# A change to a kernel

A Trainium2 kernel in raw Bass. Each change is traced through the code before it is run; then its result is given, and at the end why.

## The inputs

From the reference program:

~~~python
D_MODEL = 1024
BATCH = 1
SEQ = 256
DEPTH = 2
MLA_HEADS = 6
MLA_NOPE = 64
MLA_ROPE = 32
MLA_V = 64
MLA_Q_RANK = 256
MLA_KV_RANK = 128
MLA_WIDTH = MLA_HEADS * MLA_V
LRU_WIDTH = 384
LRU_BLOCKS = 6
LRU_BLOCK = LRU_WIDTH // LRU_BLOCKS
LRU_C = 8.0
CONV_WIDTH = 4
CONV_PAD = (1, 2)
SWA_Q_HEADS = 4
SWA_KV_HEADS = 2
SWA_HEAD_DIM = 64
SWA_WINDOW = 128
SWA_WIDTH = SWA_Q_HEADS * SWA_HEAD_DIM
MIX_WIDTH = MLA_WIDTH + LRU_WIDTH + SWA_WIDTH
BLOCK_Q = 128
ROPE_THETA = 10000.0
EPS = 1e-6
NEG_BIG = -1e30
IN_SPLITS = (MLA_Q_RANK, MLA_KV_RANK, MLA_ROPE,
             SWA_WIDTH, SWA_KV_HEADS * SWA_HEAD_DIM, SWA_KV_HEADS * SWA_HEAD_DIM,
             LRU_WIDTH, LRU_WIDTH)
IN_WIDTH = 1696
PEER_HEADS = 8
PEER_NKEYS = 128
PEER_EXPERTS = PEER_NKEYS * PEER_NKEYS
PEER_DKEY = 256
PEER_TOPK = 16
PEER_CHUNK = 128
kernel_name = 'hybrid_mla_rglru_swa_peer_encoder'
~~~

The reference program's inputs, by name, type and shape:

~~~text
x: float32 [1, 256, 1024]
positions: int32 [1, 256]
norm_mix: float32 [2, 1024]
w_in: float32 [2, 1024, 1696]
q_norm: float32 [2, 256]
w_uq: float32 [2, 256, 576]
kv_norm: float32 [2, 128]
w_ukv: float32 [2, 128, 768]
conv_w: float32 [2, 4, 384]
conv_b: float32 [2, 384]
lru_wa: float32 [2, 2, 6, 64, 64]
lru_ba: float32 [2, 2, 6, 64]
lru_wx: float32 [2, 2, 6, 64, 64]
lru_bx: float32 [2, 2, 6, 64]
lru_lambda: float32 [2, 2, 384]
swa_sink: float32 [2, 4]
grp_norm: float32 [2, 1024]
w_out: float32 [2, 1024, 1024]
norm_ffn: float32 [2, 1024]
peer_wq: float32 [2, 1024, 2048]
peer_subkeys: float32 [2, 2, 128, 128]
peer_u: float32 [2, 16384, 1024]
peer_v: float32 [2, 16384, 1024]
norm_final: float32 [1024]
~~~

## The kernel

This version passes the check below. Parts that the changes do not touch are left out, as marked.

~~~python
from contextlib import ExitStack
import numpy as np
import concourse.bass as bass
from concourse import mybir
EPS = 1e-6
NEG_BIG = -1e30
P = 128
D = 1024
DC = D // P
SEQ = 256
NT = SEQ // P
DEPTH = 2
H_MLA, NOPE, ROPE, V_MLA = 6, 64, 32, 64
QK = NOPE + ROPE
Q_RANK, KV_RANK = 256, 128
MLA_W = H_MLA * V_MLA
LRU_W = 384
LC = LRU_W // P
LRU_C = 8.0
HALO = 3
H_SWA, KV_SWA, HD = 4, 2, 64
SWA_W = H_SWA * HD
WINDOW = 128
IN_A = Q_RANK + KV_RANK + ROPE + SWA_W + 2 * KV_SWA * HD
IN_W = IN_A + 2 * LRU_W
# ... lines 26 to 29 left out
NK = 128
TOP = 16
SLOTS = PH * TOP
GT = 8
HK = NK // 2
# ... lines 35 to 47 left out
C_ID, C_IOTA, C_INV, C_MASK = 0, 128, 256, 304
C_EPS = C_MASK + NT * SEQ
C_W = C_EPS + 1
NF = HD // 2 + ROPE // 2
V_NMIX, V_NFFN, V_QN, V_KVN, V_GRP = 0, 8, 16, 18, 19
# ... lines 53 to 59 stand in the diff
            return ctx.enter_context(nc.semaphore(name))
        base_byte = -(-nc.sbuf_base // 32) * 32
        ctx.enter_context(nc.sbuf_tensor("arena", [P, 53200], F32))
        def at(name, word, shape, dt=F32):
            return nc.alloc_sbuf_tensor_at(name, shape, dt, offset=base_byte + 4 * word)
        const = at("const", 0, [P, C_W])
        cos = at("cos", 824, [P, NT, NF])
        sin = at("sin", 920, [P, NT, NF])
        vec = at("vec", 1016, [P, V_W])
        skT = at("skT", 1080, [P, 2, NK])
        stat = at("stat", 1336, [P, 256])
        x = at("x", 1600, [P, NT, D])
        xT = at("xT", 3648, [P, DC, SEQ])
        mixT = at("mixT", 5696, [P, DC, SEQ])
        ARENA_A = 7744
        ARENA_B = ARENA_A + 32768
        win_a = at("win_a", ARENA_A, [P, DC, IN_A])
        win_b = at("win_b", ARENA_A + DC * IN_A, [P, DC, 2 * LRU_W])
        wq = at("wq", ARENA_A, [P, 2 * PH, DC, P])
        wout = at("wout", ARENA_A + 16384, [P, DC, D])
        wuq = at("wuq", ARENA_A + 24576, [P, 2, H_MLA * QK])
        wukv = at("wukv", ARENA_A + 25728, [P, H_MLA * (NOPE + V_MLA)])
        wlru = at("wlru", ARENA_A + 26496, [P, 12, P])
        xs = at("xs", ARENA_A + 28032, [P, NT, D])
        ropeA = at("ropeA", ARENA_A + 28032, [P, 384])
        ropeB = at("ropeB", ARENA_A + 28032 + 384, [P, 384])
        ones = at("ones", ARENA_A + 32384, [P, P])
# ... lines 87 to 93 stand in the diff
        lr = at("lr", ARENA_A + 1552, [P, 2, LC, SEQ])
        li = at("li", ARENA_A + 3088, [P, 2, LC, SEQ])
        la = at("la", ARENA_A + 4624, [P, 2, LC, SEQ])
        lt = at("lt", ARENA_A + 6160, [P, 2, LC, SEQ])
        proj = at("proj", ARENA_B, [P, NT, IN_A])
# ... lines 99 to 110 left out
        ROUTE = ARENA_B + 8192
        qT = at("qT", ROUTE, [P, 2, SEQ])
        tmp = at("tmp", ROUTE + 512, [P, SEQ])
        top_v = at("top_v", ROUTE + 768, [P, NT, PH, 2, TOP])
        top_i = at("top_i", ROUTE + 1280, [P, NT, PH, 2, TOP], U32)
        top_f = at("top_f", ROUTE + 1792, [P, NT, PH, 2, TOP])
        sc = at("sc", ROUTE + 2304, [P, NT, PH, TOP])
        cand = at("cand", ROUTE + 2560, [P, 2, NT, TOP, TOP])
# ... lines 119 to 129 stand in the diff
        ident = const[:, C_ID:C_ID + P]
        iota = const[:, C_IOTA:C_IOTA + NK]
        eps = const[:, C_EPS:C_EPS + 1]
        ang = at("ang", ARENA_B, [P, 5, NT, NF])
        posi = at("posi", ARENA_B + 600, [P, NT], I32)
        posf = at("posf", ARENA_B + 608, [P, NT])
        norm_fb = at("norm_fb", ARENA_A, [P, D])
        s_const, s_pos, s_x, s_vec, s_win_a, s_win_b, s_wuq, s_wukv, s_lru, s_wout, s_wq1, s_wq0, s_sk = (
# ... lines 138 to 143 stand in the diff
        ang_ready, trig = sem("ang_ready"), sem("trig")
        x_ready, rms_ready, xs_ready, xT_ps, xT_ready = (
            sem(n) for n in ("x_ready", "rms_ready", "xs_ready", "xT_ps", "xT_ready"))
        proj_ps, proj_a, proj_d, lru_ps, lx_ready, lg_ready = (
            sem(n) for n in ("proj_ps", "proj_a", "proj_d", "lru_ps", "lx_ready", "lg_ready"))
        c_rms, cn_ready, cT_ps, cT_ready, q_ps, kv_ps, q_nope, q_rope, kv_a, k_rope, s_rope = (
            sem(n) for n in ("c_rms", "cn_ready", "cT_ps", "cT_ready", "q_ps", "kv_ps", "q_nope", "q_rope",
                             "kv_a", "k_rope", "s_rope"))
        qk_ps, qk_ready, sT_ps, sT_ready = (sem(n) for n in ("qk_ps", "qk_ready", "sT_ps", "sT_ready"))
        lam_u, lam_ready, xc_ready, gates_ps, gates_ready, a_ready, t_ready, bq_ready, b_root = (
            sem(n) for n in ("lam_u", "lam_ready", "xc_ready", "gates_ps", "gates_ready", "a_ready",
                             "t_ready", "bq_ready", "b_root"))
        osq_ready, osum_ps, orms = sem("osq_ready"), sem("osum_ps"), sem("orms")
        sc_ps, negm, p_ready, pt_ps, pt_ready, o_ps, o_done = (
            sem(n) for n in ("sc_ps", "negm", "p_ready", "pt_ps", "pt_ready", "o_ps", "o_done"))
        o_rms, on_ready, oT_ps, mix_a, mix_d, out_ps, x_mid = (
            sem(n) for n in ("o_rms", "on_ready", "oT_ps", "mix_a", "mix_d", "out_ps", "x_mid"))
        ph_q, ph_qT, ph_s, top1, cand_ready, top2, ge_in, ge_out, eg_ready, egT_ps, egT_ready = (
            sem(n) for n in ("ph_q", "ph_qT", "ph_s", "top1", "cand_ready", "top2", "ge_in", "ge_out",
                             "eg_ready", "egT_ps", "egT_ready"))
        xhi_ready, xlo_ready, one_eq, one_j_ready, one_i_ready, gate_ps, gate_ready = (
            sem(n) for n in ("xhi_ready", "xlo_ready", "one_eq", "one_j_ready", "one_i_ready", "gate_ps", "gate_ready"))
        hi_done, lo_done, blk_done, gelu_done, pf_done, p_hi, p_lo = (
            sem(n) for n in ("hi_done", "lo_done", "blk_done", "gelu_done", "pf_done", "p_hi", "p_lo"))
        def q0(lay, half):
            return (2 * lay + half) * 2 * HK
# ... lines 170 to 175 stand in the diff
            c = j % LC
            return bank[4 + 2 * (j // LC) + c // 2][:, (c % 2) * SEQ:(c % 2 + 1) * SEQ]
        def mix_bank(j):
            b, w = (j // 2, j % 2) if j < 3 else (2, j - 3)
            return bank[b][:, w * SEQ:(w + 1) * SEQ]
        block = ctx.enter_context(nc.Block())
        @block.sync
        def _(sp):
            sp.dma_start(x[:], x_in).then_inc(s_x, 16)
            sp.dma_start(const[:], const_in).then_inc(s_const, 16)
            sp.dma_start(posi[:], pos_in).then_inc(s_pos, 16)
            for lay in range(DEPTH):
                if lay == 0:
                    sp.dma_start(vec[:], vec_in[lay]).then_inc(s_vec, 16)
                    for c in range(DC):
                        sp.dma_start(win_a[:, c], w_in[lay, :, c * IN_A:(c + 1) * IN_A]).then_inc(s_win_a, 16)
                    sp.dma_start(win_b[:], w_in[lay, :, DC * IN_A:]).then_inc(s_win_b, 16)
                else:
                    sp.wait_ge(p_lo, halves(lay, 0) * HK // 2)
# ... lines 195 to 207 left out
                sp.dma_start(x_spill, x[:]).then_inc(s_spill, 16)
                for s in range(RAWS):
                    sp.dma_start(raw[:, s], peer_u[lay, s]).then_inc(ld_raw[s], 16)
                for half in range(2):
                    for table, run in ((peer_u, 0), (peer_v, HK)):
                        first = 1 if half == 0 and run == 0 else 0
                        def turn(m):
                            for s in range(RAWS):
# ... lines 216 to 236 stand in the diff
            sp.wait_ge(pf_done, 2 * DEPTH * TURNS)
            sp.dma_start(norm_fb[:], norm_f.partition_broadcast(P)).then_inc(s_nf, 16)
            sp.wait_ge(final, NT)
            sp.dma_start(out, xs[:]).then_inc(s_out, 16)
            sp.wait_ge(s_out, 16)
        @block.tensor
        def _(pe):
            mm = nc.tensor.matmul
            tr = nc.tensor.transpose
            def transpose_x(o_):
                pe.wait_ge(xs_ready, 2 * (o_ + 1))
                for c in range(DC):
# ... lines 249 to 254 left out
            for lay in range(DEPTH):
                transpose_x(2 * lay)
                pe.wait_ge(s_win_a, 16 * DC * (lay + 1))
# ... lines 258 to 265 left out
                pe.wait_ge(s_win_b, 16 * (lay + 1))
# ... lines 267 to 411 left out
                def u_block(s, q, g, wait_gelu=True):
                    pe.wait_ge(hi_done, q + 1)
                    if wait_gelu:
                        pe.wait_ge(gelu_done, g - 1)
                    u_ = hl[s % 2][:].rearrange("p w (c e) -> p w c e", c=DC)
                    for c in range(DC):
                        for xh in (x_hi, x_lo):
                            mm(bank[4 + s % 2][:, 0:SEQ], u_[:, 0, c, :], xh[:, c, :],
                               start=c == 0 and xh is x_hi, stop=False)
                    pe.wait_ge(lo_done, q + 1)
                    for c in range(DC):
                        last = mm(bank[4 + s % 2][:, 0:SEQ], u_[:, 1, c, :], x_hi[:, c, :], start=False,
                                  stop=c == DC - 1)
                    last.then_inc(blk_done, 1)
# ... lines 426 to 437 stand in the diff
                        pe.wait_ge(p_lo, pair + 1)
                    for ph, vh in ((0, 0), (1, 0), (0, 1)):
                        if vh:
                            pe.wait_ge(lo_done, q + 1)
                        for n in range(NT):
                            for w in range(2):
                                t0 = (s % 2) * SEQ + n * P
                                last = mm(bank[2 * n + w][:], p_hl[:, s // 2, ph, t0:t0 + P],
                                          hl[s % 2][:, vh, w * 512:(w + 1) * 512], start=first and ph == vh,
                                          stop=last_block and vh == 1)
                    last.then_inc(blk_done, 1)
# ... lines 449 to 458 stand in the diff
                        pe.wait_ge(eg_ready, lay + 1)
                        for w in range(3):
                            for n in range(NT):
# ... lines 462 to 475 stand in the diff
                    with pe.Fori(1, TURNS - 1) as m:
                        for s in range(4):
                            v_block(s, m * 4 + (V + s), m * 2 + (R + s // 2))
                    for s in range(4):
                        v_block(s, V + HK - 4 + s, R + HK // 2 - 2 + s // 2, last_block=half == 1 and s == 3)
        @block.scalar
        def _(act):
            af = nc.scalar.activation
            def rms(o_):
                act.wait_ge(x_ready, 4 * (o_ + 1))
                for n in range(NT):
                    af(xs[:, n, :], x[:, n, :], ACT.Square, accum_out=stat[:, n:n + 1])
                act.drain()
                af(stat[:, 2:4], stat[:, 0:2], ACT.Sqrt, bias=eps, scale=1.0 / D).then_inc(rms_ready, 1)
            def copy_xT(o_, gain):
                for b in (0, 2):
                    act.wait_ge(xT_ps, 4 * o_ + b + 1)
                    for c in (2 * b, 2 * b + 1):
                        af(xT[:, c, :], bank[4 + b][:, (c % 2) * SEQ:(c % 2 + 1) * SEQ], ACT.Copy,
                           scale=vec[:, gain + c:gain + c + 1]).then_inc(xT_ready, 1)
            act.wait_ge(s_const, 16)
            act.wait_ge(ang_ready, 1)
            af(sin[:], ang[:, 1], ACT.Sin).then_inc(trig, 1)
            af(cos[:], ang[:, 2], ACT.Sin).then_inc(trig, 1)
            for lay in range(DEPTH):
                rms(2 * lay)
                act.wait_ge(s_vec, 16 * (lay + 1))
                af(stat[:, 16:22], vec[:, V_LAM:V_LAM + 6], ACT.Abs)
                act.drain()
                af(stat[:, 16:22], stat[:, 16:22], ACT.Exp, scale=-1.0).then_inc(lam_u, 1)
                copy_xT(2 * lay, V_NMIX)
                HALF = IN_A // 2
                for half in range(2):
                    act.wait_ge(proj_ps, 4 * lay + half + 1)
                    af(proj[:, 0, half * HALF:(half + 1) * HALF], bank[half][:, 0:HALF],
                       ACT.Copy).then_inc(proj_a, 1)
# ... lines 512 to 519 left out
                af(stat[:, 10:12], stat[:, 6:8], ACT.Sqrt, bias=eps, scale=1.0 / KV_RANK).then_inc(c_rms, 1)
                for c in range(LC):
                    j = LC + c
                    act.wait_ge(lru_ps, 6 * (lay + 1))
                    af(lg[:, c, :], lru_bank(j), ACT.Gelu).then_inc(lg_ready, 1)
                act.wait_ge(cT_ps, lay + 1)
                for j in range(3):
                    g = V_QN + j if j < 2 else V_KVN
                    af(cT[:, j, :], bank[j // 2][:, (j % 2) * SEQ:(j % 2 + 1) * SEQ], ACT.Copy,
                       scale=vec[:, g:g + 1]).then_inc(cT_ready, 1)
                for n in range(NT):
                    for half in range(2):
                        act.wait_ge(q_ps, 4 * lay + 2 * n + half + 1)
                        b = bank[2 * n + half][:, 0:3 * QK].rearrange("p (h d) -> p h d", h=3)
                        af(qb[:, n, 3 * half:3 * half + 3, 0:NOPE], b[:, :, 0:NOPE], ACT.Copy).then_inc(q_nope, 1)
                for n in range(NT):
                    for half in range(2):
# ... lines 537 to 539 left out
                        af(vb[:, n, 3 * half:3 * half + 3, :], b[:, :, NOPE:], ACT.Copy).then_inc(kv_a, 1)
                for h in range(H_MLA):
                    act.wait_ge(qk_ps, H_MLA * lay + h + 1)
                    af(qkT[0:QK, h, :], bank[h % 4][0:QK, :], ACT.Copy).then_inc(qk_ready, 1)
                for g in range(12):
                    d, kind, c = g // 6, (g // 3) % 2, g % 3
                    act.wait_ge(gates_ps, 12 * lay + 2 * (g // 2) + 2)
                    v0 = (V_BX if kind else V_BA) + 3 * d + c
                    af((li if kind else lr)[:, d, c, :], bank[4 + (g // 2) % 2][:, (g % 2) * SEQ:(g % 2 + 1) * SEQ],
                       ACT.Sigmoid, bias=vec[:, v0:v0 + 1]).then_inc(gates_ready, 1)
# ... lines 550 to 558 left out
                for h in range(NH):
# ... lines 560 to 562 left out
                    for n in range(NT):
                        src = bank[h % 2] if h < H_MLA else sw
# ... lines 565 to 573 left out
                    if h == 6:
                        act.wait_ge(bq_ready, lay + 1)
                        af(lr[:], lr[:], ACT.Sqrt, scale=2.0).then_inc(b_root, 1)
# ... lines 577 to 583 left out
                af(stat[:, 170:172], stat[:, 166:168], ACT.Sqrt, bias=eps, scale=1.0 / SWA_W).then_inc(o_rms, 1)
                act.wait_ge(osum_ps, lay + 1)
                af(lt[:, 1, 0, :], bank[4][:, 0:SEQ], ACT.Sqrt, bias=eps, scale=1.0 / LRU_W).then_inc(orms, 1)
                act.wait_ge(oT_ps, lay + 1)
                for j in range(3):
                    af(mixT[:, j, :], mix_bank(j), ACT.Copy,
                       scale=vec[:, V_GRP + j:V_GRP + j + 1]).then_inc(mix_a, 1)
                rms(2 * lay + 1)
                copy_xT(2 * lay + 1, V_NFFN)
                def split_hi(s, q, ld):
                    act.wait_ge(ld_raw[s], ld)
                    if type(q) is not int or q > 1:
                        act.wait_ge(blk_done, q - 1)
                    af(hl[s % 2][:, 0], raw[:, s], ACT.Copy).then_inc(hi_done, 1)
                def hi_at(s, Q, m=None):
                    if m is None:
                        split_hi(s, Q + s, 4 * Q + 16)
                    else:
                        split_hi(s, m * 4 + (Q + s), m * 16 + (4 * Q + 16))
# ... lines 603 to 613 stand in the diff
                    af(p_hl[:, s, 0], act_g[:, bass.ds(i * SEQ, 2 * SEQ)], ACT.Copy).then_inc(p_hi, 1)
                Q = q0(lay, 0)
                hi_at(0, Q)
                hi_at(1, Q)
                for i in range(2 * PH):
                    act.wait_ge(ph_q, 16 * lay + i + 1)
                    if i >= 2:
# ... lines 621 to 627 stand in the diff
                        if s > 1:
                            activate(s, Q + s - 2, s - 2)
# ... lines 630 to 636 stand in the diff
                    if half == 0:
# ... lines 638 to 659 stand in the diff
                        if s % 2:
                            split_p((s + 1) // 2 % 2, V + s - 1, s + 1, F + 1 + (s + 1) // 4)
                    with act.Fori(1, TURNS - 1) as m:
                        for s in range(4):
                            hi_at(s, V, m)
                            if s % 2:
                                split_p((s + 1) // 2 % 2, m * 4 + (V + s - 1), m * 4 + (s + 1),
                                        m + (F + 1 + (s + 1) // 4))
                    for s in range(4):
                        hi_at(s, V + HK - 4)
                        if s == 1:
                            split_p(1, V + HK - 4, HK - 2, F + TURNS)
            rms(2 * DEPTH)
        @block.vector
        def _(dve):
            v = nc.vector
            cp, tt, ts, stt = v.tensor_copy, v.tensor_tensor, v.tensor_scalar, v.scalar_tensor_tensor
            def scale_x(o_):
# ... lines 678 to 680 left out
                for n in range(NT):
                    ts(xs[:, n, :], x[:, n, :], stat[:, 2 + n:3 + n], None, ALU.mult).then_inc(xs_ready, 1)
            def copy_xT(o_, gain):
                for b in (1, 3):
                    dve.wait_ge(xT_ps, 4 * o_ + b + 1)
                    for c in (2 * b, 2 * b + 1):
                        ts(xT[:, c, :], bank[4 + b][:, (c % 2) * SEQ:(c % 2 + 1) * SEQ],
                           vec[:, gain + c:gain + c + 1], None, ALU.mult).then_inc(xT_ready, 1)
# ... lines 689 to 709 left out
            for w, quarter in ((1, 0.0), (2, 0.25)):
# ... lines 711 to 714 left out
                src = ang[:, 0]
                for part in (TWO_PI_1, TWO_PI_2, TWO_PI_3):
                    stt(ang[:, w], ang[:, 3], -part, src, ALU.mult, ALU.add)
                    src = ang[:, w]
# ... lines 719 to 726 left out
            for lay in range(DEPTH):
# ... lines 728 to 748 left out
                ts(n8, s8, -1.0, None, ALU.mult).then_inc(lam_ready, 1)
# ... lines 750 to 769 left out
                for n in range(NT):
                    src = proj[:, n, SQ0:SV0].rearrange("p (h w d) -> p h w d", h=6, w=2)
                    rotate(src[:, :, 0], src[:, :, 1], src, n, 6, HD // 2).then_inc(s_rope, 1)
                for n in range(NT):
                    src = proj[:, n, KR0:KR0 + ROPE].rearrange("p (h w d) -> p h w d", h=1, w=2)
                    rotate(src[:, :, 0], src[:, :, 1], src, n, 1, ROPE // 2)
                    cp(kb[:, n, :, NOPE:], proj[:, n, KR0:KR0 + ROPE].unsqueeze(1)
                       .broadcast_to([P, H_MLA, ROPE])).then_inc(k_rope, 1)
                for n in range(NT):
                    for half in range(2):
                        dve.wait_ge(q_nope, 4 * lay + 2 * n + half + 1)
                        src = (bank[2 * n + half][:, 0:3 * QK].rearrange("p (h d) -> p h d", h=3)[:, :, NOPE:]
# ... lines 782 to 785 left out
                for k in range(HALO + 1):
                    for c in range(LC):
                        w_ = vec[:, V_CW + LC * k + c:V_CW + LC * k + c + 1]
                        src = lxp[:, c, k:k + SEQ]
# ... lines 790 to 800 left out
                def row_max(h):
# ... lines 802 to 804 left out
                    if h < H_MLA:
                        v.reduce_max(mx, bank[h % 2][:].rearrange("p (n k) -> p n k", n=NT), AX.X)
                        dve.drain()
                        ts(nm, mx, -QK ** -0.5, None, ALU.mult).then_inc(negm, 1)
                    else:
# ... lines 810 to 816 left out
                        ts(nm, mx, vec[:, g:g + 1], -1.0, ALU.max, ALU.mult).then_inc(negm, 1)
# ... lines 818 to 836 left out
                def lru_gain():
# ... lines 838 to 842 left out
                    tt(flat(lr), flat(lr), flat(lt), ALU.mult).then_inc(bq_ready, 1)
# ... lines 844 to 854 left out
                def lru_out():
# ... lines 856 to 860 left out
                    tt(lt[:, 0].rearrange("p c t -> p (c t)"), f[0], f[0], ALU.mult).then_inc(osq_ready, 1)
# ... lines 862 to 886 left out
                for c in range(LC):
                    stt(mixT[:, 3 + c, :], lr[:, 0, c, :], vec[:, V_GRP + 3 + c:V_GRP + 4 + c], lt[:, 1, 0, :],
                        ALU.mult, ALU.mult).then_inc(mix_d, 1)
                dve.wait_ge(oT_ps, lay + 1)
                for j in (3, 4):
                    ts(mixT[:, 3 + j, :], mix_bank(j),
                       vec[:, V_GRP + 3 + j:V_GRP + 4 + j], None, ALU.mult).then_inc(mix_d, 1)
# ... lines 894 to 903 left out
                def split_lo(s, q):
                    dve.wait_ge(hi_done, q + 1)
                    tt(hl[s % 2][:, 1], raw[:, s], hl[s % 2][:, 0], ALU.subtract).then_inc(lo_done, 1)
# ... lines 907 to 932 left out
                Q = q0(lay, 0)
                for i in range(PH):
                    top_keys(2 * i)
                    if i == 1:
                        split_lo(0, Q)
                        split_lo(1, Q + 1)
                    if i == PH - 1:
                        dve.wait_ge(ph_q, 16 * (lay + 1))
                        tt(parts[2], parts[1], parts[0], ALU.subtract).then_inc(xlo_ready, 1)
# ... lines 942 to 944 left out
                split_lo(2, Q + 2)
                top_pairs(PH - 1)
                split_lo(3, Q + 3)
                dve.drain()
                s3 = sc[:].rearrange("p n h s -> p (n h) s")
                big = stat[:, 208:224]
                cp(big, s3[:, :, 0])
                dve.drain()
# ... lines 953 to 958 stand in the diff
                cp(cf[:].rearrange("p w n h s -> p (w n h s)"), ca[:].rearrange("p w n h s -> p (w n h s)"))
                cp(top_f[:].rearrange("p n h w s -> p (n h w s)"), top_i[:].rearrange("p n h w s -> p (n h w s)"))
                dve.drain()
                shape = [P, NT, TOP, TOP]
                i16 = const[:, C_IOTA:C_IOTA + TOP].unsqueeze(1).unsqueeze(1).broadcast_to(shape)
                def decode(h):
                    dve.drain()
                    for w in range(2):
                        c_ = cf[:, w, :, bass.ds(h, 1), :].rearrange("p n a s -> p n (a s)")
                        tt(hot[:, w], c_.unsqueeze(3).broadcast_to(shape), i16, ALU.is_equal)
                    dve.drain()
                    for w in range(2):
                        f_ = top_f[:, :, bass.ds(h, 1), w, :].rearrange("p n a s -> p n (a s)")
                        tt(hot[:, w], hot[:, w], f_.unsqueeze(2).broadcast_to(shape), ALU.mult)
# ... lines 973 to 1002 stand in the diff
                                decode(m)
                    if half == 0:
                        dve.drain()
                        dve.wait_ge(ge_out, lay + 1)
                        gs = stat[:, 176:192]
                        v.reduce_sum(gs, s3, AX.X)
                        dve.drain()
                        v.reciprocal(gs, gs)
                        dve.drain()
                        tt(eg[:, 2].rearrange("p n h s -> p (n h) s"), s3,
# ... lines 1013 to 1047 stand in the diff
                            split_p(1, R + HK // 2 - 1, HK - 2)
                dve.wait_ge(blk_done, q0(lay + 1, 0))
                dve.wait_ge(s_back, 16 * (lay + 1))
                for n in range(NT):
                    for half in range(2):
                        w = slice(half * 512, (half + 1) * 512)
                        tt(x[:, n, w], x_back[:, n, w], bank[2 * n + half][:], ALU.add)
                dve.drain()
                v.memset(stat[:, 12:13], 0.0).then_inc(x_ready, 4)
            scale_x(2 * DEPTH)
            dve.wait_ge(s_nf, 16)
            dve.drain()
            for n in range(NT):
                tt(xs[:, n, :], xs[:, n, :], norm_fb[:], ALU.mult).then_inc(final, 1)
        @block.gpsimd
        def _(pool):
            for lay in range(DEPTH):
                if lay:
                    pool.wait_ge(p_lo, halves(lay, 0) * HK // 2)
                nc.gpsimd.memset(wlru[:], 0.0).then_inc(zeroed, 1)
                nc.gpsimd.memset(ones[:], 1.0).then_inc(ones_ready, 1)
                for i in range(PH):
# ... lines 1070 to 1073 left out
                    for n in range(NT):
                        last = nc.gpsimd.tensor_tensor(
                            cand[:, i % 2, n], top_v[:, n, h, 0].unsqueeze(2).broadcast_to([P, TOP, TOP]),
                            top_v[:, n, h, 1].unsqueeze(1).broadcast_to([P, TOP, TOP]), ALU.add)
                    last.then_inc(cand_ready, 1)
                def times_gate(s, g, t0):
# ... lines 1080 to 1093 stand in the diff
    a = {k: np.asarray(v) for k, v in inputs.items()}
    L = DEPTH
    def chunks(w, parts):
        return w.reshape(L, parts, P, -1).transpose(0, 2, 1, 3)
    def columns(v_):
        return v_.reshape(L, -1, P).transpose(0, 2, 1)
    const = np.zeros((P, C_W), np.float32)
    const[:, C_ID:C_ID + P] = np.eye(P)
    const[:, C_IOTA:C_IOTA + NK] = np.arange(NK)
    const[:, C_INV:C_INV + HD // 2] = 10000.0 ** (-np.arange(0, HD, 2, dtype=np.float32) / HD)
    const[:, C_INV + HD // 2:C_INV + NF] = 10000.0 ** (-np.arange(0, ROPE, 2, dtype=np.float32) / ROPE)
    query = np.arange(SEQ).reshape(NT, P, 1)
    far = np.abs(query - np.arange(SEQ)) > WINDOW
    const[:, C_MASK:C_MASK + NT * SEQ] = np.where(far, NEG_BIG, 0.0).transpose(1, 0, 2).reshape(P, -1)
    const[:, C_EPS] = EPS
    vec = np.concatenate(
# ... lines 1110 to 1115 left out
    gates = np.stack([a["lru_wa"], a["lru_wx"]], axis=2).reshape(L, 2, 2, LC, 2, 64, 64)
    gates = gates.transpose(0, 4, 5, 1, 2, 3, 6).reshape(L, P, 12, 64)
    wq = a["peer_wq"].reshape(L, DC, P, 2 * PH, P).transpose(0, 2, 3, 1, 4)
    sub = a["peer_subkeys"].transpose(0, 3, 1, 2)
    pu = a["peer_u"].reshape(L, NK, NK, DC, P).transpose(0, 1, 4, 3, 2).reshape(L, NK, P, D)
    arrays = {
        "x": a["x"].reshape(NT, P, D).transpose(1, 0, 2), "pos": a["positions"].reshape(NT, P).T,
        "const": const, "vec": vec, "w_in": win,
        "w_uq": chunks(a["w_uq"], 2), "w_ukv": a["w_ukv"], "w_lru": gates, "w_out": chunks(a["w_out"], DC),
        "w_q": wq, "sub_k": sub, "peer_u": pu, "peer_v": a["peer_v"].reshape(L, NK, P, D),
        "norm_f": a["norm_final"]}
    arrays = {k + "_dram": np.ascontiguousarray(v_) for k, v_ in arrays.items()}
    nc = _bacc.Bacc("TRN2", target_bir_lowering=False, num_devices=1)
    args = [nc.dram_tensor(k, v_.shape, mybir.dt.from_np(v_.dtype), kind="ExternalInput").ap()
# ... lines 1130 to 1136 stand in the diff
~~~

## The check

Each version is built for the chip and then run in the instruction-level simulator with its race detector on. The run must end, and the outputs must be finite and agree with the reference within bounds. A version can fail by a data race, a semaphore race, a deadlock, NaN or inf, wrong values, a read of memory that it has not written, or a refusal by the build. The simulator fills memory that was never written with NaN and refuses most reads of bytes that still belong to an earlier tile.

## Change 1, to the kernel above

~~~diff
--- before.py
+++ after.py
@@ -53,7 +53,7 @@
 V_CW, V_CB, V_BA, V_BX, V_LAM, V_SINK = 27, 39, 42, 48, 54, 60
 V_W = 64
 def encoder(nc, x_in, pos_in, const_in, vec_in, w_in, w_uq, w_ukv, w_lru, w_out, w_q, sub_k,
-            peer_u, peer_v, norm_f, x_spill, out):
+            peer_u, peer_v, norm_f, x_spill, gates_dram, out):
     ctx = ExitStack()
     with ctx:
         def sem(name):
@@ -87,7 +87,7 @@
         qb = at("qb", ARENA_A + 30080, [P, NT, H_MLA, QK])
         kb = at("kb", ARENA_A + 31232, [P, NT, H_MLA, QK])
         hot = at("hot", ARENA_A, [P, 2, NT, TOP, TOP])
-        gates = at("gates", ARENA_A, [P, HK * SEQ])
+        gates = at("gates", ARENA_A, [P, SEQ * HK])
         act_g = at("act_g", ARENA_A + HK * SEQ, [P, HK * SEQ])
         lxp = at("lxp", ARENA_A, [P, LC, SEQ + HALO])
         xc = at("xc", ARENA_A + 784, [P, LC, SEQ])
@@ -119,11 +119,12 @@
         ci = at("ci", ROUTE + 3584, [P, NT, PH, TOP], U32)
         egT = at("egT", ROUTE + 3728, [P, 3, SEQ])
         one_j = at("one_j", ROUTE, [P, 2, GT, NK])
-        one_i = at("one_i", ROUTE + 2048, [P, 2, GT, HK])
+        gate_out = at("gate_out", ROUTE + 2048, [P, 2, GT * HK])
         p_hl = at("p_hl", ROUTE, [P, 2, 2, 2 * SEQ], F32R)
         ca = at("ca", 1600, [P, 2, NT, PH, TOP], U32)
         cf = at("cf", 2112, [P, 2, NT, PH, TOP])
         eg = at("eg", 2624, [P, 3, NT, PH, TOP])
+        one_i = at("one_i", 1600, [P, 2, GT, NK])
         x_lo = at("x_lo", 3648, [P, DC, SEQ], F32R)
         x_hi = at("x_hi", 5696, [P, DC, SEQ], F32R)
         bank = [ctx.enter_context(nc.psum_tensor(f"bank{b}", [P, 512], F32)) for b in range(8)]
@@ -138,6 +139,7 @@
             sem("ld_" + n) for n in ("const", "pos", "x", "vec", "win_a", "win_b", "wuq", "wukv", "lru",
                                      "wout", "wq1", "wq0", "sk"))
         final = sem("final")
+        gates_out, gates_back = sem("gates_out"), sem("gates_back")
         s_nf, s_spill, s_back, s_out = sem("ld_nf"), sem("spilled"), sem("x_back"), sem("stored")
         ld_raw = [sem(f"ld_raw{s}") for s in range(RAWS)]
         zeroed, ones_ready = sem("zeroed"), sem("ones_ready")
@@ -170,6 +172,7 @@
         def halves(lay, half):
             return 2 * lay + half
         NG = SEQ // GT
+        GB = GT // 2
         U_LOW = (HK - NG) // 4
         TURNS = HK // 4
         def lru_bank(j):
@@ -216,21 +219,40 @@
                                 sp.wait_ge(lo_done, m * 4 + (q0(lay, half) + run + s - 3))
                                 sp.dma_start(raw[:, s], table[lay, bass.ds(m * 4 + (half * HK + s), 1)]
                                              .rearrange("a p e -> p (a e)")).then_inc(ld_raw[s], 16)
-                        if not (half and run) or lay + 1 == DEPTH:
+                        def gates_in(m, g):
+                            sp.dma_start(gates[:, bass.ds(m * (2 * GT * HK) + g * GT * HK, 2 * GT * HK)]
+                                         .rearrange("p (g e) -> p g e", g=2),
+                                         gates_dram[bass.ds(m * 2 + g, 2)].rearrange("g p e -> p g e")
+                                         ).then_inc(gates_back, 16)
+                        MID = TURNS // 2
+                        if half == 0 and run:
+                            with sp.Fori(0, MID) as m:
+                                turn(m)
+                            sp.wait_ge(pf_done, (halves(lay, 0) + 1) * TURNS)
+                            sp.wait_ge(gates_out, 16 * NG * (lay + 1))
+                            with sp.Fori(MID, TURNS) as m:
+                                turn(m)
+                                gates_in(m, -2 * MID)
+                        elif half and not run:
+                            with sp.Fori(0, NG // 2 - MID) as m:
+                                turn(m)
+                                gates_in(m, 2 * MID)
+                            with sp.Fori(NG // 2 - MID, TURNS) as m:
+                                turn(m)
+                        elif half and lay + 1 < DEPTH:
+                            with sp.Fori(0, TURNS - DC) as m:
+                                turn(m)
+                            sp.wait_ge(pf_done, (halves(lay, 1) + 1) * TURNS)
+                            sp.dma_start(vec[:], vec_in[lay + 1]).then_inc(s_vec, 16)
+                            with sp.Fori(TURNS - DC, TURNS) as m:
+                                turn(m)
+                                c = m - (TURNS - DC)
+                                sp.dma_start(win_a[:, bass.ds(c, 1)].rearrange("p a n -> p (a n)"),
+                                             w_in[lay + 1, :, bass.ds(c * IN_A, IN_A)]).then_inc(s_win_a, 16)
+                            sp.dma_start(win_b[:], w_in[lay + 1, :, DC * IN_A:]).then_inc(s_win_b, 16)
+                        else:
                             with sp.Fori(first, TURNS) as m:
                                 turn(m)
-                            continue
-                        with sp.Fori(0, TURNS - DC) as m:
-                            turn(m)
-                        sp.wait_ge(pf_done, halves(lay, 1) * TURNS + -(-DC * IN_A // (4 * SEQ)))
-                        sp.dma_start(vec[:], vec_in[lay + 1]).then_inc(s_vec, 16)
-                        with sp.Fori(TURNS - DC, TURNS) as m:
-                            turn(m)
-                            c = m - (TURNS - DC)
-                            sp.dma_start(win_a[:, bass.ds(c, 1)].rearrange("p a n -> p (a n)"),
-                                         w_in[lay + 1, :, bass.ds(c * IN_A, IN_A)]).then_inc(s_win_a, 16)
-                        sp.wait_ge(pf_done, halves(lay, 1) * TURNS + -(-DC * IN_W // (4 * SEQ)))
-                        sp.dma_start(win_b[:], w_in[lay + 1, :, DC * IN_A:]).then_inc(s_win_b, 16)
                 sp.wait_ge(lo_done, q0(lay + 1, 0))
                 sp.wait_ge(s_spill, 16 * (lay + 1))
                 sp.dma_start(x_back[:], x_spill).then_inc(s_back, 16)
@@ -426,12 +448,13 @@
                 def gate_group(s, g, wait_gate=True):
                     pe.wait_ge(one_i_ready, g + 1)
                     pe.wait_ge(one_j_ready, g + 1)
-                    if wait_gate:
-                        pe.wait_ge(gate_ready, g - 1)
-                    for t in range(GT):
-                        last = mm(bank[6 + s % 2][:, t * HK:(t + 1) * HK], one_j[:, s % 2, t, :],
-                                  one_i[:, s % 2, t, :], start=True, stop=True)
-                    last.then_inc(gate_ps, 1)
+                    for b in range(2):
+                        if wait_gate:
+                            pe.wait_ge(gate_ready, g * 2 + (b - 1))
+                        for t in range(GB):
+                            last = mm(bank[6 + b][:, t * NK:(t + 1) * NK], one_j[:, s % 2, b * GB + t, :],
+                                      one_i[:, s % 2, b * GB + t, :], start=True, stop=True)
+                        last.then_inc(gate_ps, 1)
                 def v_block(s, q, pair, first=False, last_block=False):
                     pe.wait_ge(hi_done, q + 1)
                     if s % 2 == 0:
@@ -449,10 +472,10 @@
                 pe.wait_ge(xhi_ready, lay + 1)
                 pe.wait_ge(xlo_ready, lay + 1)
                 for half in range(2):
-                    Q, G, H = q0(lay, half), halves(lay, half) * HK, halves(lay, half) * NG
+                    Q, G, H = q0(lay, half), halves(lay, half) * HK, lay * NG
                     for s in range(4):
                         u_block(s, Q + s, G + s, G + s > 1)
-                    with pe.Fori(1, U_LOW) as m:
+                    with pe.Fori(1, TURNS if half else U_LOW) as m:
                         for s in range(4):
                             u_block(s, m * 4 + (Q + s), m * 4 + (G + s))
                     if half == 0:
@@ -462,14 +485,13 @@
                                 last = tr(bank[6 + w // 2][:, (w % 2) * SEQ + n * P:(w % 2) * SEQ + (n + 1) * P],
                                           eg[:, w, n].rearrange("p h s -> p (h s)"), ident)
                         last.then_inc(egT_ps, 1)
-                    for s in range(4):
-                        g = G + 4 * U_LOW + s
-                        u_block(s, Q + 4 * U_LOW + s, g)
-                        gate_group(s, H + s, H + s > 1)
-                    with pe.Fori(1, NG // 4) as m:
                         for s in range(4):
-                            u_block(s, m * 4 + (Q + 4 * U_LOW + s), m * 4 + (G + 4 * U_LOW + s))
-                            gate_group(s, m * 4 + (H + s))
+                            u_block(s, Q + 4 * U_LOW + s, G + 4 * U_LOW + s)
+                            gate_group(s, H + s, H + s > 0)
+                        with pe.Fori(1, NG // 4) as m:
+                            for s in range(4):
+                                u_block(s, m * 4 + (Q + 4 * U_LOW + s), m * 4 + (G + 4 * U_LOW + s))
+                                gate_group(s, m * 4 + (H + s))
                     V, R = Q + HK, halves(lay, half) * HK // 2
                     for s in range(4):
                         v_block(s, V + s, R + s // 2, first=half == 0 and s == 0)
@@ -603,11 +625,20 @@
                 def activate(s, q, i):
                     act.wait_ge(blk_done, q + 1)
                     af(act_g[:, bass.ds(i * SEQ, SEQ)], bank[4 + s % 2][:, 0:SEQ], ACT.Gelu).then_inc(gelu_done, 1)
-                gates_v = gates[:].rearrange("p (i t) -> p t i", t=SEQ)
                 def copy_gates(s, g, t0):
-                    act.wait_ge(gate_ps, g + 1)
-                    af(gates_v[:, bass.ds(t0, GT), :], bank[6 + s % 2][:].rearrange("p (t i) -> p t i", t=GT),
-                       ACT.Copy).then_inc(gate_ready, 1)
+                    for b in range(2):
+                        act.wait_ge(gate_ps, g * 2 + (b + 1))
+                        if b == 0 and (type(g) is not int or g > 1):
+                            act.wait_ge(gates_out, g * 16 - 16)
+                        src = bank[6 + b][:].rearrange("p (t i) -> p t i", t=GB)
+                        af(gates[:, bass.ds(t0 * HK + b * GB * HK, GB * HK)].rearrange("p (t i) -> p t i", t=GB),
+                           src[:, :, 0:HK], ACT.Copy)
+                        af(gate_out[:, s % 2, b * GB * HK:(b + 1) * GB * HK].rearrange("p (t i) -> p t i", t=GB),
+                           src[:, :, HK:], ACT.Copy).then_inc(gate_ready, 1)
+                def store_gates(s, g, n):
+                    act.wait_ge(gate_ready, g * 2 + 2)
+                    nc.scalar.dma_start(gates_dram[bass.ds(n, 1)].rearrange("a p e -> p (a e)"),
+                                        gate_out[:, s % 2]).then_inc(gates_out, 16)
                 def split_p(s, pair, i, v_after):
                     act.wait_ge(pf_done, v_after)
                     act.wait_ge(blk_done, pair)
@@ -621,7 +652,7 @@
                         act.wait_ge(ph_s, 16 * lay + i - 1)
                     af(qT[:, i % 2, :], bank[i % 2][:, 0:SEQ], ACT.Copy).then_inc(ph_qT, 1)
                 for half in range(2):
-                    Q, H = q0(lay, half), halves(lay, half) * NG
+                    Q, H = q0(lay, half), lay * NG
                     for s in range(4):
                         if half or s > 1:
                             hi_at(s, Q)
@@ -630,7 +661,7 @@
                     if half == 0:
                         act.wait_ge(ge_in, lay + 1)
                         af(sc[:], sc[:], ACT.Exp).then_inc(ge_out, 1)
-                    with act.Fori(1, U_LOW) as m:
+                    with act.Fori(1, TURNS if half else U_LOW) as m:
                         for s in range(4):
                             hi_at(s, Q, m)
                             activate(s, m * 4 + (Q + s - 2), m * 4 + (s - 2))
@@ -638,22 +669,30 @@
                         act.wait_ge(egT_ps, lay + 1)
                         af(egT[:, 0:2, :].rearrange("p w t -> p (w t)"), bank[6][:], ACT.Copy)
                         af(egT[:, 2, :], bank[7][:, 0:SEQ], ACT.Copy).then_inc(egT_ready, 1)
-                    for s in range(4):
-                        hi_at(s, Q + 4 * U_LOW)
-                        activate(s, Q + 4 * U_LOW + s - 2, 4 * U_LOW + s - 2)
-                        if s > 1:
-                            copy_gates(s, H + s - 2, (s - 2) * GT)
-                    with act.Fori(1, NG // 4) as m:
                         for s in range(4):
-                            hi_at(s, Q + 4 * U_LOW, m)
-                            activate(s, m * 4 + (Q + 4 * U_LOW + s - 2), m * 4 + (4 * U_LOW + s - 2))
-                            copy_gates(s, m * 4 + (H + s - 2), m * (4 * GT) + (s - 2) * GT)
+                            hi_at(s, Q + 4 * U_LOW)
+                            if s > 2:
+                                store_gates(s - 3, H + s - 3, s - 3)
+                            activate(s, Q + 4 * U_LOW + s - 2, 4 * U_LOW + s - 2)
+                            if s > 1:
+                                copy_gates(s, H + s - 2, (s - 2) * GT)
+                        with act.Fori(1, NG // 4) as m:
+                            for s in range(4):
+                                hi_at(s, Q + 4 * U_LOW, m)
+                                store_gates(s - 3, m * 4 + (H + s - 3), m * 4 + (s - 3))
+                                activate(s, m * 4 + (Q + 4 * U_LOW + s - 2), m * 4 + (4 * U_LOW + s - 2))
+                                copy_gates(s, m * 4 + (H + s - 2), m * (4 * GT) + (s - 2) * GT)
                     V, R, F = Q + HK, halves(lay, half) * HK // 2, halves(lay, half) * TURNS
                     hi_at(0, V)
                     activate(0, Q + HK - 2, HK - 2)
-                    copy_gates(0, H + NG - 2, (NG - 2) * GT)
+                    if half == 0:
+                        store_gates(1, H + NG - 3, NG - 3)
+                        copy_gates(0, H + NG - 2, (NG - 2) * GT)
                     activate(1, Q + HK - 1, HK - 1)
-                    copy_gates(1, H + NG - 1, (NG - 1) * GT)
+                    if half == 0:
+                        store_gates(0, H + NG - 2, NG - 2)
+                        copy_gates(1, H + NG - 1, (NG - 1) * GT)
+                        store_gates(1, H + NG - 1, NG - 1)
                     split_p(0, V, 0, F + 1)
                     for s in range(1, 4):
                         hi_at(s, V)
@@ -953,6 +992,7 @@
                 tt(s3, s3, big.unsqueeze(2).broadcast_to([P, NT * PH, TOP]), ALU.subtract).then_inc(ge_in, 1)
                 cif = ci[:].rearrange("p n h s -> p (n h s)")
                 caf = ca[:].rearrange("p w n h s -> p w (n h s)")
+                dve.wait_ge(s_spill, 16 * (lay + 1))
                 ts(caf[:, 0], cif, 4, None, ALU.logical_shift_right)
                 ts(caf[:, 1], cif, TOP - 1, None, ALU.bitwise_and)
                 dve.drain()
@@ -973,30 +1013,30 @@
                     dve.drain()
                     for w in range(2):
                         v.reduce_sum(eg[:, w, :, bass.ds(h, 1), :].rearrange("p n a s -> p n (a s)"), hot[:, w], AX.X)
-                def one_hots(s, g, half, t0, wait_ps=True):
+                def one_hots(s, g, t0, wait_ps=True):
                     if wait_ps:
-                        dve.wait_ge(gate_ps, g - 1)
+                        dve.wait_ge(gate_ps, g * 2 - 2)
                     k1, k2 = (egT[:, w, bass.ds(t0, GT)].unsqueeze(2) for w in range(2))
-                    sh = [P, GT, HK]
-                    tt(one_i[:, s % 2], const[:, C_IOTA + half * HK:C_IOTA + (half + 1) * HK].unsqueeze(1)
-                       .broadcast_to(sh), k1.broadcast_to(sh), ALU.is_equal).then_inc(one_eq, 1)
                     sh = [P, GT, NK]
+                    tt(one_i[:, s % 2], iota.unsqueeze(1).broadcast_to(sh), k1.broadcast_to(sh),
+                       ALU.is_equal).then_inc(one_eq, 1)
                     tt(one_j[:, s % 2], iota.unsqueeze(1).broadcast_to(sh), k2.broadcast_to(sh),
                        ALU.is_equal).then_inc(one_j_ready, 1)
-                def weigh(m, f):
-                    w_ = bass.ds(m * (4 * SEQ), 4 * SEQ)
-                    tt(act_g[:, w_], act_g[:, w_], gates[:, w_], ALU.mult).then_inc(pf_done, 1)
+                def weigh(m):
+                    a_ = act_g[:, bass.ds(m * (4 * SEQ), 4 * SEQ)].rearrange("p (i t) -> p i t", i=4)
+                    tt(a_, a_, gates[:].rearrange("p (t i) -> p i t", i=HK)[:, bass.ds(m * 4, 4), :],
+                       ALU.mult).then_inc(pf_done, 1)
                 def split_p(s, pair, i):
                     dve.wait_ge(p_hi, pair + 1)
                     tt(p_hl[:, s, 1], act_g[:, bass.ds(i * SEQ, 2 * SEQ)], p_hl[:, s, 0],
                        ALU.subtract).then_inc(p_lo, 1)
                 decode(0)
                 for half in range(2):
-                    Q, H = q0(lay, half), halves(lay, half) * NG
+                    Q, H = q0(lay, half), lay * NG
                     if half:
                         for s in range(4):
                             split_lo(s, Q + s)
-                    with dve.Fori(1, U_LOW) as m:
+                    with dve.Fori(1, TURNS if half else U_LOW) as m:
                         for s in range(4):
                             split_lo(s, m * 4 + (Q + s))
                             if half == 0 and s == 1:
@@ -1013,35 +1053,37 @@
                            gs.unsqueeze(2).broadcast_to([P, NT * PH, TOP]), ALU.mult).then_inc(eg_ready, 1)
                         split_lo(0, Q + 4 * U_LOW)
                         dve.wait_ge(egT_ready, lay + 1)
-                    if half:
-                        dve.wait_ge(blk_done, Q)
-                    for s in range(4):
-                        if half or s:
-                            split_lo(s, Q + 4 * U_LOW + s)
-                        one_hots(s, H + s, half, s * GT, H + s > 1)
-                    with dve.Fori(1, NG // 4) as m:
                         for s in range(4):
-                            split_lo(s, m * 4 + (Q + 4 * U_LOW + s))
-                            one_hots(s, m * 4 + (H + s), half, m * (4 * GT) + s * GT)
+                            if s:
+                                split_lo(s, Q + 4 * U_LOW + s)
+                            one_hots(s, H + s, s * GT, H + s > 1)
+                        with dve.Fori(1, NG // 4) as m:
+                            for s in range(4):
+                                split_lo(s, m * 4 + (Q + 4 * U_LOW + s))
+                                one_hots(s, m * 4 + (H + s), m * (4 * GT) + s * GT)
                     V, R, F = Q + HK, halves(lay, half) * HK // 2, halves(lay, half) * TURNS
                     split_lo(0, V)
-                    dve.wait_ge(gate_ready, H + NG)
+                    if half:
+                        dve.wait_ge(gates_back, 16 * (NG // 2) * (lay + 1))
+                    else:
+                        dve.wait_ge(gate_ready, 2 * (H + NG))
                     dve.wait_ge(gelu_done, (halves(lay, half) + 1) * HK)
-                    weigh(0, F)
+                    weigh(0)
                     split_p(0, R, 0)
                     for s in range(1, 4):
                         split_lo(s, V + s)
                         if s == 2:
-                            weigh(1, F + 1)
+                            weigh(1)
                         if s % 2:
                             split_p((s + 1) // 2 % 2, R + (s + 1) // 2, s + 1)
-                    with dve.Fori(1, TURNS - 1) as m:
-                        for s in range(4):
-                            split_lo(s, m * 4 + (V + s))
-                            if s == 2:
-                                weigh(m + 1, F + 1)
-                            if s % 2:
-                                split_p((s + 1) // 2 % 2, m * 2 + (R + (s + 1) // 2), m * 4 + (s + 1))
+                    for first, last_turn in ((1, TURNS // 2), (TURNS // 2, TURNS - 1)):
+                        with dve.Fori(first, last_turn) as m:
+                            for s in range(4):
+                                split_lo(s, m * 4 + (V + s))
+                                if s % 2 == 0 and first == 1:
+                                    weigh(m * 2 + s // 2)
+                                if s % 2:
+                                    split_p((s + 1) // 2 % 2, m * 2 + (R + (s + 1) // 2), m * 4 + (s + 1))
                     for s in range(4):
                         split_lo(s, V + HK - 4 + s)
                         if s == 1:
@@ -1080,14 +1122,12 @@
                     pool.wait_ge(one_eq, g + 1)
                     nc.gpsimd.tensor_tensor(
                         one_i[:, s % 2], one_i[:, s % 2],
-                        egT[:, 2, bass.ds(t0, GT)].unsqueeze(2).broadcast_to([P, GT, HK]),
+                        egT[:, 2, bass.ds(t0, GT)].unsqueeze(2).broadcast_to([P, GT, NK]),
                         ALU.mult).then_inc(one_i_ready, 1)
                 pool.wait_ge(egT_ready, lay + 1)
-                for half in range(2):
-                    H = halves(lay, half) * NG
-                    with pool.Fori(0, NG // 2) as m:
-                        for s in range(2):
-                            times_gate(s, m * 2 + (H + s), m * (2 * GT) + s * GT)
+                with pool.Fori(0, NG // 2) as m:
+                    for s in range(2):
+                        times_gate(s, m * 2 + (lay * NG + s), m * (2 * GT) + s * GT)
 def kernel(**inputs):
     import concourse.bacc as _bacc
     from concourse.bass_utils import run_bass_kernel_spmd as _run
@@ -1130,7 +1170,8 @@
             for k, v_ in arrays.items()]
     spill = nc.dram_tensor("x_spill_dram", (P, NT, D), F32, kind="Internal").ap()
     out = nc.dram_tensor("out_dram", (P, NT, D), F32, kind="ExternalOutput").ap()
-    encoder(nc, *args, spill, out)
+    gates_dram = nc.dram_tensor("gates_dram", (SEQ // GT, P, GT * HK), F32, kind="Internal").ap()
+    encoder(nc, *args, spill, gates_dram, out)
     r = _run(nc, [arrays], core_ids=[0])
     got = r.results[0]["out_dram"]
     return got.transpose(1, 0, 2).reshape(1, SEQ, D)
~~~

### Trace

1. Diff, in order.
   - A DRAM scratch `gates_dram` [32, P, 512] is added.
   - `gates` keeps 16384 words but becomes token-major. `gate_out` (2 x 512 words) takes ROUTE+2048. `one_i` grows to 2048 words and moves to word 1600.
   - Semaphores `gates_out` and `gates_back` are added, and `GB` = 4.
   - SP gets reload DMAs `gates_in` and a new split of turns.
   - PE `gate_group` uses banks 6 and 7 for every group, in half 0 only.
   - ACT `copy_gates` makes two copies per bank, and `store_gates` issues DMAs.
   - DVE gains an `s_spill` wait, full-width one-hots, a strided `weigh` and two loops of V turns.
   - Pool runs one pass per layer.

2. Constants. HK = 64, NG = 32, TURNS = 16, U_LOW = 8, MID = 8. With IN_A = 928, `win_a` plus `win_b` fill 7424 + 6144 = 13568 words, which lie inside `gates`.

3. Does the new `one_i` (1600..3648) destroy live data? It covers `x`, `ca`, `cf` and `eg` (2624..3392). The `eg` transposes feed `egT_ps`, ACT copies them and raises `egT_ready`, and DVE runs `dve.wait_ge(egT_ready, lay + 1)` before `one_hots`. The spill of `x` is covered by the added `dve.wait_ge(s_spill, 16 * (lay + 1))`. It ends before `x_lo` at 3648. No clash.

4. `gate_out` covers ROUTE+2048..3072, which holds part of `top_f`, all of `sc` and part of `cand`. ACT writes it only after a gate matmul, which follows the one-hots and so the last reads of `sc` and `top_f`. It has the exact span of the old `one_i`, and `one_j` stops at ROUTE+2048. This closes.

5. Matmul shape: four tokens of 128 columns give 512 fp32, one bank. Each product is a lone `start=True, stop=True`, so clearing the bits of its neighbours loses no sum. ACT takes columns 0:64 to `gates` and 64:128 to `gate_out`, matching expert rows 0..63 and 64..127. Values agree.

6. Bank reuse: PE waits `gate_ready >= g*2 + (b-1)`. For g=1, b=0 it needs 1, the copy of bank 6 for group 0. For g=1, b=1 it needs 2. For g=31, b=1 it needs 62, which is group 30's second copy. ACT attaches the increment to the second copy, and its queue is strict FIFO. Different banks may be read and written together.

7. One-hot slots: group g reuses the slot of g-2, free once `gate_ps` reaches 2(g-2)+2 = 2g-2, the value awaited. Pool visits groups 0..31 in order, with t0 = 16m + 8s, ending at 248. In layer 1 the count starts at 32 in all four engines.

8. Reload indices: `gates_in(m, -16)` for m = 8..15 takes groups 0..15, with offset 8192 - 8192 = 0 at first. `gates_in(m, 16)` for m = 0..7 takes groups 16..31. That is 16 DMAs and 256 increments per layer, and DVE awaits 16*16*(lay+1). Several are in flight, but the wait is for the full total, so no subset can meet it.

9. Does SP deadlock at its `pf_done` wait? Turns 0..7 load V blocks 0..31. DVE issues `weigh(0)` and `weigh(1)`, then in turns 1..7 `weigh(m*2 + s//2)`, that is 2..15. The last comes at turn 7, s=2, after block 30. All needed blocks are loaded, so `pf_done` reaches 16. The same holds in half 1 before the next layer's weights are loaded. No cycle there, and `gates` is not overwritten early.

10. `weigh` views `gates` as (t i) -> i t, with 64 experts per token, and takes 4 experts by 256 tokens, matching `act_g`. In half 0 it follows `gate_ready >= 2*(H+NG)`, in half 1 the reload. ACT's `split_p` needs `pf_done` F+m+2 for pair start 4m+4, which is `weigh(m+1)`. These counts agree.

11. Now the outgoing DMA. `store_gates` waits `gate_ready >= g*2+2`, so the source is written before the read. The slot is then reused by `copy_gates`, guarded by:
   `act.wait_ge(gates_out, g * 16 - 16)`.
   Copying group g reuses the slot of group g-2. The value 16(g-1) is meant to say that stores 0..g-2 have landed. Which stores have been issued by then?

12. First trips by hand, layer 0.
   - s=2: copy 0, slot 0.
   - s=3: store 0, then copy 1, slot 1, with no wait because g=1.
   - m=1, s=0: `store_gates(-3, 1, 1)` issues store 1; slot -3 % 2 = 1 is right. Then copy 2, slot 0, waits `gates_out >= 16`.

   At that wait stores 0 and 1 are both outstanding. Nothing has waited on store 0: store 1 waits only on `gate_ready >= 4`. Sixteen can come from store 0, from store 1, or from a mixture.

13. Middle trip, g=10: copy 9 waited for 128, at best stores 0..7. Store 9 is issued next, then copy 10 waits for 144. Stores 8 and 9 may both be in flight, and part of store 9's increments can stand in for store 8's. The last copy, g=31, has the same form with stores 29 and 30.

14. Does queue order save it? Both stores come from the ACT queue. The Trainium skill, on DMA, states that completion is not FIFO per issuing engine, and that two DMAs in flight on one semaphore let a wait pass before the earlier one has fully landed; it asks for one semaphore per in-flight slot. The visible raw loads keep that form with `ld_raw[s]`, while `gates_out` is one semaphore for two `gate_out` slots. The fault stays open.

15. Consequence: ACT may overwrite `gate_out` slot 0 while store 0 still reads it, so the same place is also a possible data race on bytes. The root is a wait that different increments can satisfy. SP's later wait for 16*NG*(lay+1) is a full total and is sound.

16. Weighing: layouts, PSUM reuse, SP turns and arena overlaps close. The intermediate `gates_out` wait does not, and it occurs on the first loop trip of every schedule. The forecast is a semaphore race at copy 2; the overwritten store slot is its secondary face, and a pass would require the detector to accept same-queue completion order.

Verdict before the run: it fails with a semaphore race (chance of passing: 17 in 100).

### Result

The version failed with a semaphore race.

~~~text
SemaphoreRace: Activation (I-9399) waits for semaphore $114 gates_out >= 16, which can be met by Activation (I-4992) (incremented it to 16) and also by Activation (I-5028) (incremented it to 32): on hardware the wait may pass after either.
~~~

## Trying a fix

Steps 11 to 14 found this fault. The awaited `gates_out >= 16` is copy 2's `g * 16 - 16`; the two ACT increments, to 16 and to 32, fit stores 0 and 1, both outstanding there. A repair is one semaphore per `gate_out` slot, with `store_gates`, `copy_gates` and the SP total rewritten to match.

~~~diff
--- before.py
+++ after.py
@@ -140,5 +140,6 @@
                                      "wout", "wq1", "wq0", "sk"))
         final = sem("final")
-        gates_out, gates_back = sem("gates_out"), sem("gates_back")
+        gates_out = [sem(f"gates_out{s}") for s in range(2)]
+        gates_back = sem("gates_back")
         s_nf, s_spill, s_back, s_out = sem("ld_nf"), sem("spilled"), sem("x_back"), sem("stored")
         ld_raw = [sem(f"ld_raw{s}") for s in range(RAWS)]
@@ -230,5 +231,6 @@
                                 turn(m)
                             sp.wait_ge(pf_done, (halves(lay, 0) + 1) * TURNS)
-                            sp.wait_ge(gates_out, 16 * NG * (lay + 1))
+                            for s in range(2):
+                                sp.wait_ge(gates_out[s], 16 * (NG // 2) * (lay + 1))
                             with sp.Fori(MID, TURNS) as m:
                                 turn(m)
@@ -630,5 +632,5 @@
                         act.wait_ge(gate_ps, g * 2 + (b + 1))
                         if b == 0 and (type(g) is not int or g > 1):
-                            act.wait_ge(gates_out, g * 16 - 16)
+                            act.wait_ge(gates_out[s % 2], g * 8 - 8 * (s % 2))
                         src = bank[6 + b][:].rearrange("p (t i) -> p t i", t=GB)
                         af(gates[:, bass.ds(t0 * HK + b * GB * HK, GB * HK)].rearrange("p (t i) -> p t i", t=GB),
@@ -639,5 +641,5 @@
                     act.wait_ge(gate_ready, g * 2 + 2)
                     nc.scalar.dma_start(gates_dram[bass.ds(n, 1)].rearrange("a p e -> p (a e)"),
-                                        gate_out[:, s % 2]).then_inc(gates_out, 16)
+                                        gate_out[:, s % 2]).then_inc(gates_out[s % 2], 16)
                 def split_p(s, pair, i, v_after):
                     act.wait_ge(pf_done, v_after)
~~~

Copy g now waits on its own slot for 16 * (g // 2): 16 at g=2 and g=3, 256 at g=32 and g=33. Store g is issued after copy g, so nothing uncounted is in flight on that semaphore. Each slot has 16 stores per layer, which gives SP's 256 * (lay + 1). One more semaphore is used. What remains is a second fault hidden behind the first, such as a race on reused memory in left-out lines; the printed orderings leave a pass likely. Chance of passing: 84 in 100.

The patched version passed the check.

The run confirms that one semaphore per `gate_out` slot, with the SP total split to match, clears the race and that no hidden fault shows in the simulator; the patched version was not run on a chip. The patch cures the fault. It gives up none of the change: the store of group g-1 may still be in flight while group g is copied. `gates_back` needs no mending, since DVE waits for its full total.

## Why change 1 failed

The rule is the Trainium skill's DMA page: completion is not FIFO per issuing engine, and when two DMAs in flight share one semaphore, a wait that counts only the earlier one can pass before that one has fully landed. Before the change there was no gate store and no `gate_out` slot to reuse, so nothing here could race in this way.

By the skill page a chip could be harmed too: copy 2 could overwrite slot 0 while store 0 still reads it, sending wrong gates to DRAM. Not run.

The trace in hindsight. The forecast was right. Step 12 decided it, step 14 supplied the rule, and step 13's recount holds: copy 10 waits for 144, nine stores, with stores 8 and 9 possibly in flight. Step 4 names no last read of `cand`; that read and step 9's load order rest partly on left-out lines. The patched version keeps the arena layout, the bank reuse, the SP turns and the strided `weigh`, so those doubts close for the simulator. The overwrite in step 15 is the same fault seen in memory; the patched version removes it through the per-slot waits.

To carry over. When a change adds double-buffered DMA stores, list which stores are already issued at each intermediate wait. If two slots share one semaphore and the newer store is issued before the wait that does not count it, with nothing ordering its increments after the older store's, they can help to meet that wait, even when both stores come from the same queue. A newer store issued only after the wait does no harm.
